# A change to a kernel

A Trainium2 kernel in raw Bass. Each change is traced through the code before it is run; then its result is given, and at the end why.

## The inputs

From the reference program:

~~~python
D_MODEL = 1024
BATCH = 1
SEQ = 512
DEPTH = 2
N_MIXERS = 2
N_POOL_LAYERS = (DEPTH + 1) // 2
N_ATTN_LAYERS = DEPTH // 2
POOL_WINDOWS = (2, 4, 8, 16)
N_POOL_GROUPS = len(POOL_WINDOWS)
POOL_GC = D_MODEL // N_POOL_GROUPS
HEAD_DIM = 64
N_HEADS = D_MODEL // HEAD_DIM
N_KV_HEADS = 4
N_GROUPS = N_HEADS // N_KV_HEADS
WINDOW = 128
BLOCK = 128
QKV_DIM = (N_HEADS + 2 * N_KV_HEADS) * HEAD_DIM
D_FF = 2816
CONV_W = 3
RMS_EPS = 1e-6
DEPTH_2 = 1
N_MIXERS_2 = 4
D_FF_2 = 4 * D_MODEL
CONV_KERNEL = 31
SHORT_CONV = 3
FOX_HEADS = 16
FOX_HEAD_DIM = D_MODEL // FOX_HEADS
Q_BLOCK = 128
GLA_HEADS = 4
GLA_DK = D_MODEL // 2
GLA_DV = D_MODEL
GLA_DK_HEAD = GLA_DK // GLA_HEADS
GLA_DV_HEAD = GLA_DV // GLA_HEADS
GLA_GATE_RANK = 16
GLA_TAU = 16.0
GLA_CHUNK = 64
_drawn_inputs = setup_inputs
def setup_inputs(seed=0):
    out = dict(first_inputs(seed))
    for name, value in second_inputs(seed + 1).items():
        if name != "x":
            out[name + "_2"] = value
    return out
def setup_inputs(seed=0):
    import zlib
    import numpy as np
    out = dict(_drawn_inputs(seed))
    spreads = {}
    factors = {'attn_b_qkv': 3.691,
     'attn_sinks': 3.156,
     'ffn_conv_b': 3.04,
     'a_b_in_2': 4.511,
     'a_ln_b_2': 5.132,
     'a_b_out_2': 3.093}
    for name, (base, spread) in spreads.items():
        noise = np.random.default_rng([zlib.crc32(name.encode()), seed]).standard_normal(out[name].shape)
        drawn = base * np.exp(spread * noise) if base else spread * noise
        out[name] = jnp.asarray(drawn.astype(out[name].dtype))
    for name, factor in factors.items():
        out[name] = (out[name] * factor).astype(out[name].dtype)
    return out
~~~

## The kernel

This version passes the check below. Parts that the changes do not touch are left out, as marked.

~~~python
from contextlib import ExitStack
import numpy as np
import concourse.bass as bass
from concourse import mybir
F32 = mybir.dt.float32
F32R = mybir.dt.float32r
ALU = mybir.AluOpType
ACT = mybir.ActivationFunctionType
AX_X = mybir.AxisListType.X
P = 128
D = 1024
T = 512
C = D // P
NBLK = T // P
EPS = 1e-6
WINDOWS = (2, 4, 8, 16)
PAD = max(WINDOWS)
HEADS, KV, HD = 16, 4, 64
# ... lines 19 to 21 left out
MLP_PARTS = (8, 8, 8, 8)
TAPS = 31
PE_TAPS = (6, 6, 8, 8, 12, 12, 20, 14)
SHIFTS = (2, 2, 4, 4, 4, 4, 4, 2)
APART = (0, C - 1)
GROUP = tuple(P // s for s in SHIFTS)
ROUNDS = tuple(n // s for n, s in zip(PE_TAPS, SHIFTS))
SPREAD = {s: (SHIFTS.index(s), C - SHIFTS[::-1].index(s)) for s in set(SHIFTS)}
# ... lines 30 to 44 stand in the diff
ADDED = tuple(e for e in LOW_AT if e not in POOL_LOW)
# ... lines 46 to 52 stand in the diff
MASKED = -1.0e30
OVERLAY = 17584
MIX_STEPS = 16
VEC_PARTS = [("pool_b", C), ("pool_scale", C), ("g_mix0", C), ("g_mix1", C), ("g_ffn0", C), ("g_ffn1", C),
             ("g_final", C), ("g_mix2", C), ("g_mlp2", C), ("b_qkv", 12), ("b_in", 2 * C), ("conv_b", C),
             ("ln_g", C), ("ln_b", C), ("b_out", C), ("sinks", HEADS), ("glu", 2 * FF_PAIRS * 8),
             ("conv_w", C * TAPS)]
VEC = {}
# ... lines 61 to 65 left out
CST_DIST, CST_INV, CST_ID = 0, 2 * P, 2 * P + PAD
CST_COLS = CST_ID + P
# ... lines 68 to 70 left out
STEPS = [(pr, n, ih) for pr in range(2) for n in range(NBLK) for ih in range(2)]
# ... lines 72 to 81 left out
class Phase:
    def __init__(self, name, weights, units, tiles, unit, chain):
        self.name, self.weights, self.units, self.tiles = name, weights, units, tiles
        self.unit, self.chain = unit, chain
        self.end_chain = chain + (2 * units if name == "pool" else units)
def plan(w):
    phases, unit, chain = {}, 0, 0
    def add(name, weights, units, tiles):
        nonlocal unit, chain
        phases[name] = ph = Phase(name, weights, units, tiles, unit, chain)
        unit, chain = unit + units, ph.end_chain
    def add_mlp(kind, parts, per_part):
# ... lines 94 to 97 left out
        for what, q in order:
            if what == "up":
                add(f"{kind}_up{q}", w[f"{kind}_up{q}"], per_part * parts[q], C)
# ... lines 101 to 128 left out
def build(nc, xT, vec_in, cst_in, w_in, out):
    ph, UNITS, CHAINS = plan(w_in)
    order = list(ph.values())
    with ExitStack() as ctx:
        def sb(name, shape, dt=F32, scope=ctx):
            return scope.enter_context(nc.sbuf_tensor(name, shape, dt))
        def sem(name):
            return ctx.enter_context(nc.semaphore(name))
# ... lines 137 to 166 left out
        with ExitStack() as own:
            hv = sb("hv", [P, C, T], F32, own)
            hc = sb("hc", [P, HC, TAPS - 1 + T], F32, own)
            dg = sb("dg", [P, DIAGS, max(ROUNDS), P], F32, own)
            tapped = sb("tapped", [P, PARTS, T], F32, own)
            shifted = sb("shifted", [P, 2, max(SHIFTS), max(PE_TAPS) - min(SHIFTS) + T], F32, own)
# ... lines 173 to 176 left out
        cst = sb("cst", [P, CST_COLS])
        ones = sb("ones", [P, P])
# ... lines 179 to 182 left out
        r1 = sb("r1", [P, T])
        rms = sb("rms", [P, T])
        rinv = sb("rinv", [P, T])
        ssum = sb("ssum", [P, 2, T])
        sq = sb("sq", [P, 2, T])
        u = sb("u", [P, 4, 2 + T])
        tmp = sb("tmp", [P, 4, T])
        gate = sb("gate", [P, 2, T])
        prod = sb("prod", [P, 2, T])
        bank = [ctx.enter_context(nc.psum_tensor(f"bank{b}", [P, T], F32)) for b in range(8)]
        acc = bank[0:4]
        norm = bank[4:6]
# ... lines 195 to 205 left out
        acc_free = sem("acc_free")
# ... lines 207 to 217 left out
        rms_ready = sem("rms_ready")
        rinv_ready = sem("rinv_ready")
# ... lines 220 to 258 left out
        conv_done = sem("conv_done")
        tapped_ready = sem("tapped_ready")
        tapped_steps = sem("tapped_steps")
        tap_steps = sem("tap_steps")
        late_steps = sem("late_steps")
        own_added = sem("own_added")
        hv_ready = sem("hv_ready")
        hv_squared = sem("hv_squared")
# ... lines 267 to 272 stand in the diff
        sqsum_done = sem("sqsum_done")
        ln_scaled = sem("ln_scaled")
        ln_silu = sem("ln_silu")
        ln_hi = sem("ln_hi")
        ln_lo = sem("ln_lo")
        stored = sem("stored")
        ident = cst[:, CST_ID:CST_ID + P]
        def v(name, e=0):
            return col(vec, VEC[name] + e)
        qb, qs = pbs, q_scale
        dist = cst[:, CST_DIST:CST_DIST + 2 * P]
        def own_taps(c):
            return range(PE_TAPS[c] + POOL_TAPS[c], TAPS - LATE_TAPS[c])
# ... lines 286 to 292 left out
        def wo_bank(j):
            kh, th, c = WO_HALVES[j]
            if kh == 1 and th == 1 and c >= 2:
                return bank[c]
            return acc[j % 2]
        def wait_wo_evicted(eng, j):
            if wo_unit_end(j):
                eng.wait_ge(acc_free, ph["wo"].chain + wo_ends(j))
# ... lines 301 to 308 stand in the diff
        GAIN = {"pool": "g_mix0", "ffn0": "g_ffn0", "qkv": "g_mix1", "ffn1": "g_ffn1", "mlp": "g_mlp2"}
        X = {"ffn0": 0, "qkv": C, "ffn1": 2 * C, "ain": 4 * C, "mlp": 5 * C}
        SS = {"ffn0": 1, "qkv": 10, "ffn1": 19, "ain": 36, "mlp": 36 + 17}
        SQ = {"ffn0": 0, "qkv": 8, "ffn1": 16, "ain": 32, "mlp": 48}
        ND = {"ffn0": 0, "qkv": 1, "ffn1": 2, "ain": 3, "mlp": 5}
        RR = {"pool": 0, "ffn0": 1, "qkv": 2, "ffn1": 3, "ain": 4, "mlp": 7}
        pair0, act0 = {}, {}
        pairs = acts = 0
# ... lines 317 to 334 left out
        def wait_low(eng, unit, passed=0):
            if isinstance(unit, int) and unit - ph["ain"].unit in POOL_LOW:
                eng.wait_ge(low_made, POOL_LOW.index(unit - ph["ain"].unit) + 1)
# ... lines 338 to 341 left out
        def passed(p):
            return len(OTHER_LOW) if p.unit > ph["aout"].unit else 0
# ... lines 344 to 347 left out
        def _(sp):
            def load(p, i, k):
                unit = p.unit + SLOTS * i + k
                if isinstance(unit, int) and unit < SLOTS:
                    free, at = None, unit - p.unit
                elif isinstance(i, int):
                    free, at = low_parts(unit - SLOTS), SLOTS * i + k
                else:
                    free, at = sp.snap(unit - SLOTS + 1 - passed(p)), sp.snap(SLOTS * i + k)
                if p.name == "ain":
                    at = at ^ 1
# ... lines 359 to 377 left out
            def load_pairs():
                w, i = VEC["conv_w"], CST_ID
                for shifts, (lo, hi) in SPREAD.items():
                    group, n = P // shifts, PAIR_TAPS[shifts]
                    ident = cst_in[0:group, i:i + group]
                    sp.dma_start(pair_id[shifts][:], bass.AP(ident.tensor, ident.offset,
                                                             [ident.ap[0], (0, shifts), (1, group)])).then_inc(pairs_loaded, 16)
# ... lines 385 to 388 left out
            def shift_hc(c):
                n, group = PE_TAPS[c] - SHIFTS[c] + T, GROUP[c]
                sp.wait_ge(hc_ready, c + 2)
                if c >= 2:
                    sp.wait_ge(conv_done, c - 1)
                for g in range(SHIFTS[c]):
                    window = hc[g * group:(g + 1) * group, c % HC, 0:n]
                    taps = bass.AP(window.tensor, window.offset, [window.ap[0], (1, SHIFTS[c]), (1, n)])
                    sp.dma_start(shifted[:, c % 2, g, 0:n], taps).then_inc(hc_shifted[c % 2], 16)
            def load_conv_stage():
                ain, aout = ph["ain"], ph["aout"]
# ... lines 400 to 428 left out
            for c in range(C):
                sp.wait_ge(acc_free, last.chain + c + 1)
# ... lines 431 to 433 left out
        def _(pool):
# ... lines 435 to 472 left out
            for m in range(2 * C):
                at = slice(m // C * 2 * P, (m // C + 1) * 2 * P)
# ... lines 475 to 506 left out
        def _(pe):
# ... lines 508 to 511 left out
            def chain(p, i, k, hi, lo):
# ... lines 513 to 515 left out
                for t in range(p.tiles):
                    w = slice(t * P, (t + 1) * P)
                    mm = three(acc[k][:], whi[:, k, w], wlo[:, k, w], hi[:, t, :], lo[:, t, :],
                               t == 0, t == p.tiles - 1)
                mm.then_inc(chain_done, 1)
            def first_chains(name, norm_name, n=2):
# ... lines 522 to 524 left out
                for t in range(C):
# ... lines 526 to 533 left out
                    for k in range(n):
                        mm = three(acc[k][:], whi[:, k, w], wlo[:, k, w], xh[:, t, :], xl[:, t, :],
# ... lines 536 to 569 left out
            def project_pooled(g):
# ... lines 571 to 576 left out
                for h in range(2):
# ... lines 578 to 582 left out
                    for e in range(2):
                        b = 2 * h + e
                        for t in range(2):
                            mm = nc.tensor.matmul(acc[n % 4][:, e * 2 * P:(e + 1) * 2 * P],
# ... lines 587 to 589 left out
            def token_sums():
                pe.wait_ge(all_summed, 1)
                for b in range(NBLK):
                    mm = nc.tensor.matmul(norm[0][:, 0:NBLK], square_of(4)[:, b * P:(b + 1) * P], pick[:, b, :],
                                          start=(b == 0), stop=(b == NBLK - 1))
                mm.then_inc(sqsum_done, 1)
            def window_mean(c):
# ... lines 597 to 599 left out
                if c in (4, 5):
                    pe.wait_ge(acc_free, c + 3)
# ... lines 602 to 604 left out
                for b in range(NBLK):
                    n = min(P + WINDOWS[g] - 1, T - b * P)
                    mm = nc.tensor.matmul(bank[BAND_BANKS[c]][:, b * P:b * P + n], zT[:, g, b, w], mixed[:, b, g, 0:n],
                                          start=(b == 0), stop=(b == NBLK - 1), skip_group_check=True)
                mm.then_inc(mean_ready, 1)
# ... lines 610 to 625 left out
            def scores(s):
# ... lines 627 to 631 left out
                for i in range(2):
                    for half in range(2):
                        rows = slice(HD * half, HD * (half + 1))
                        mm = nc.tensor.matmul(acc[2 + half][:, i * 2 * P + k0:(i + 1) * 2 * P],
# ... lines 636 to 638 left out
                mm.then_inc(scores_done, 1)
            def transposes(s):
# ... lines 641 to 644 left out
                for b in range(keys(n) // P, 2):
                    for j in range(REP):
                        mm = nc.tensor.transpose(bank[4 + b][:, j * P:(j + 1) * P],
                                                 prob[:, s % 3, j, b * P:(b + 1) * P], ident)
                mm.then_inc(pT_done, 1)
            def values(s):
# ... lines 651 to 656 left out
                for half in range(2):
                    for b in range(b0, 2):
                        for i in range(2):
                            j = 2 * half + i
                            mm = nc.tensor.matmul(bank[6][HD * i:HD * (i + 1), half * P:(half + 1) * P],
                                                  vt[:, n - 1 + b, pr, HD * half:HD * (half + 1)],
                                                  pT[:, s % 2, b, j * P:(j + 1) * P], start=(b == b0), stop=(b == 1))
                mm.then_inc(pv_done, 1)
            def value_transposes(pr):
# ... lines 666 to 668 left out
                for n in range(NBLK):
                    mm = nc.tensor.transpose(bank[7][:, n * P:(n + 1) * P],
                                             qkvT[:, 10 + pr, n * P:(n + 1) * P], ident)
                mm.then_inc(vT_done, 1)
            def qkv_tile(x):
                u, t = FIRST_UNITS + x // C, x % C
                k, w = u % SLOTS, slice(t * P, (t + 1) * P)
                if t == 0:
                    pe.wait_ge(lo_done, p.unit + u + 1)
                    pe.wait_ge(acc_free, p.chain + u - 1)
                mm = three(acc[u % 2][:], whi[:, k, w], wlo[:, k, w], xh[:, t, :], xl[:, t, :], t == 0, t == C - 1)
                if t == C - 1:
                    mm.then_inc(chain_done, 1)
            def wo_tile(x):
# ... lines 683 to 686 left out
                w = slice((4 * (c % 2) + t) * P, (4 * (c % 2) + t + 1) * P)
                last_pass = kh == 1 and th == 1
                at = wo_bank(j)
                if t == 0:
                    pe.wait_ge(lo_done, unit + 1)
                    pe.wait_ge(o_lo, 8 * kh + 4 * th + 4)
                    if j < 2:
                        pe.wait_ge(acc_free, wo.chain - 1 + j)
# ... lines 695 to 698 left out
                mm = three(at[:, 0:2 * P], whi[:, k, w], wlo[:, k, w], ohi[:, 4 * kh + t, tok_],
                           olo[:, 4 * kh + t, tok_], t == 0, t == 3)
                if t == 3:
                    mm.then_inc(chain_done if wo_unit_end(j) else wo_done, 1)
# ... lines 703 to 712 left out
            chain(p, 0, 2, xh, xl)
            chain(p, 0, 3, xh, xl)
            pe.wait_ge(cst_loaded, 16)
            value_transposes(0)
            chain(p, 1, 0, xh, xl)
            chain(p, 1, 1, xh, xl)
# ... lines 719 to 725 left out
                if s <= last:
                    scores(s)
                if s >= 3:
                    values(s - 3)
                dense(s, QKV_SLOT_TILES if s else QKV_SLOT_TILES - BEFORE_SCORES)
            for x in wo_left:
                wo_tile(x)
            wait_wo_evicted(pe, len(WO_HALVES) - C + 3)
# ... lines 734 to 754 stand in the diff
                pe.wait_ge(hv_ready, c + 1)
                pe.wait_ge(hv_squared, c + 1)
                for j, x in enumerate((hv[:, c, :], sq[:, c % 2, :])):
# ... lines 758 to 765 stand in the diff
                for k in (2 * (c % 2), 2 * (c % 2) + 1) if c else ():
                    chain(p, c // 2, k, xh, xl)
                if c >= 1:
# ... lines 769 to 797 stand in the diff
                w = slice(t * P, (t + 1) * P)
                pe.wait_ge(ln_hi, t + 1)
                for k in range(LN_UNITS):
                    nc.tensor.matmul(acc[k][:], whi[:, k, w], yhi[:, t, :], start=(t == 0), stop=False)
                    nc.tensor.matmul(acc[k][:], wlo[:, k, w], yhi[:, t, :], start=False, stop=False)
                pe.wait_ge(ln_lo, t + 1)
                for k in range(LN_UNITS):
                    mm = nc.tensor.matmul(acc[k][:], whi[:, k, w], ylo[:, t, :], start=False, stop=(t == C - 1))
                    if t == C - 1:
                        mm.then_inc(chain_done, 1)
            for k in range(LN_UNITS, p.units):
                chain(p, k // SLOTS, k % SLOTS, yhi, ylo)
            feed_forward("mlp", MLP_PARTS)
        @block.scalar
        def _(act):
            def split_hi(base, i, k, tiles=KT):
                if isinstance(i, int) and base + SLOTS * i + k >= UNITS:
                    return
                s, unit = k % SLOTS, base + SLOTS * i + k
                act.wait_ge(w_loaded[s], loads(base, i, k))
                if not (isinstance(unit, int) and unit < SLOTS):
                    act.wait_ge(chain_done, used(unit - SLOTS))
                nc.scalar.activation(whi[:, s, 0:tiles * P], raw[:, s, 0:tiles * P], ACT.Copy)\
                    .then_inc(hi_done, 1)
            def prepare(name, c, buf, reads_done):
# ... lines 823 to 830 left out
                nc.scalar.activation(row(xh, c), row(res, c), ACT.Copy, scale=gain).then_inc(xh_ready, 1)
                if name == "ain":
                    x = prod if buf else sq
# ... lines 834 to 836 left out
                else:
                    nc.scalar.activation(sq[:, buf, :], row(res, c), ACT.Square).then_inc(sq_ready, 1)
            def root(name, which=0):
                act.wait_ge(norm_done, ND[name] + 1)
                nc.scalar.activation(rms[:], norm[which][:], ACT.Sqrt, scale=1.0 / D, bias=eps[:, 0:1])\
                    .then_inc(rms_ready, 1)
            def finish(name, norm_name, reads_done):
                p = ph[name]
                def step(i):
                    for k in range(SLOTS):
                        if not (name == "aout" and isinstance(i, int) and i == 0 and k == 0):
                            split_hi(p.unit, i, k + AHEAD)
                        act.wait_ge(acc_free, p.chain + SLOTS * i + k + 1)
# ... lines 850 to 855 left out
            def ffn_up(name, layer, buf, first, buffer_free):
                p = ph[name]
                pair_base, act_base, q0 = pair0[name], act0[name], pair0[name] % FF_PAIRS
                def step(i):
                    for b in range(2):
                        pair = pair_base + 2 * i + b
                        for j in range(2):
# ... lines 863 to 870 left out
                            act.wait_ge(acc_free, p.chain + SLOTS * i + k + 1)
# ... lines 872 to 914 left out
            act.dma_start(cst[:], cst_in).then_inc(cst_loaded, 16)
# ... lines 916 to 920 left out
            def square(c):
                if c == 0:
                    act.wait_ge(x_half, 16)
                if c % 2 == 0:
                    act.wait_ge(x_in[c // 2], 16)
                nc.scalar.activation(square_of(c), res[:, c, :], ACT.Square).then_inc(squared, 1)
            def weigh_pooled(g):
                act.wait_ge(w_loaded[g], 16)
                nc.scalar.activation(wg[:, g, 0, :].rearrange("p (o n) -> p o n", o=2),
                                     raw[:, g, 0:4 * P].rearrange("p (o t n) -> p o t n", o=2, t=2)[:, :, 0, :],
                                     ACT.Copy, scale=v("g_mix0", 2 * g)).then_inc(hi_done, 1)
# ... lines 932 to 955 left out
            act.wait_ge(sqsum_done, 1)
            nc.scalar.activation(rms4[:], norm[0][:, 0:NBLK], ACT.Sqrt, scale=1.0 / D, bias=eps[:, 0:1])\
                .then_inc(rms_ready, 1)
            act.wait_ge(rinv_ready, 1)
# ... lines 960 to 970 left out
            def qkv_out(u):
                m = QKV_ORDER[u]
                act.wait_ge(acc_free, p.chain + u + 1)
# ... lines 974 to 980 left out
            def copy_v(pr):
                act.wait_ge(vT_done, pr + 1)
                nc.scalar.activation(vt[:, :, pr, :], bank[7][:].rearrange("p (n d) -> p n d", n=NBLK),
                                     ACT.Copy).then_inc(v_ready, 1)
# ... lines 985 to 1004 left out
            def prepare_half(m):
                th, c = divmod(m, C)
                at = slice(th * 2 * P, (th + 1) * 2 * P)
# ... lines 1008 to 1010 left out
                nc.scalar.activation(xh[:, c, at], res[:, c, at], ACT.Copy, scale=v("g_ffn1", c)).then_inc(xh_ready, 1)
                nc.scalar.activation(sq[:, m % 2, at], res[:, c, at], ACT.Square).then_inc(sq_ready, 1)
# ... lines 1013 to 1022 left out
            for s in range(last + 4):
# ... lines 1024 to 1031 left out
                for m in SPLIT_SLOT.get(s, ()):
                    split_hi(p.unit, 0, m)
# ... lines 1034 to 1038 left out
            for m in range(2 * (last + 4 - HALF_SLOT), 2 * C):
                if m in (C + 1, C + 3, C + 5):
                    split_hi(wo.unit, 0, C + (m - C) // 2)
# ... lines 1042 to 1044 left out
            def products(c, ks):
                for k in ks:
                    n = sum(POOL_TAPS[:c]) + k
                    if n >= PARTS:
                        m = n - PARTS
                        cm = next(j for j in range(C) if m < sum(POOL_TAPS[:j + 1]))
                        act.wait_ge(tapped_steps, sum(POOL_TAPS[:cm]) - cm + max(m - sum(POOL_TAPS[:cm]), 1))
# ... lines 1052 to 1056 left out
            def negate_high(e):
                act.wait_ge(hi_done, p.unit + e + 1)
                nc.scalar.activation(wlo[:, e % SLOTS, :], whi[:, e % SLOTS, :].bitcast(F32), ACT.Copy, scale=-1.0)\
                    .then_inc(low_negated, 1)
            def square(c):
                act.wait_ge(hv_ready, c + 1)
                if c >= 2:
                    act.wait_ge(stats_done, c - 1)
                nc.scalar.activation(sq[:, c % 2, :], hv[:, c, :], ACT.Square).then_inc(hv_squared, 1)
            def sigmoid(c):
                act.wait_ge(acc_free, p.chain + 2 * c + 1)
                nc.scalar.activation(gate[:, c % 2, :], tmp[:, 2 * (c % 2), :], ACT.Sigmoid,
                                     bias=v("b_in", C + c)).then_inc(sig_ready, 1)
            split_hi(p.unit, 0, AHEAD)
            act.wait_ge(rinv_ready, 6)
            nc.scalar.activation(rms[:], rinv[:], ACT.Sqrt, scale=1.0 / D, bias=eps[:, 1:2])\
                .then_inc(rms_ready, 1)
            nc.scalar.activation(r1[:], norm[0][:], ACT.Sqrt, scale=1.0 / D, bias=eps[:, 0:1])\
                .then_inc(rms_ready, 1)
            sigmoid(0)
            split_hi(p.unit, 0, AHEAD + 1)
            for c in range(C):
                act.wait_ge(hc_ready, c + 2)
# ... lines 1080 to 1085 stand in the diff
                    products(c, range(GATE_PRODUCTS, POOL_TAPS[c]))
                else:
                    products(c, range(2, POOL_TAPS[c]))
                if c < C - 2:
                    e = 2 * (c + AHEAD) - (c == 0)
                    split_hi(p.unit, 0, e)
                    sigmoid(c + 1)
                    if e in ADDED:
                        negate_high(e)
                    for e in range(2 * (c + AHEAD) + (c > 0), min(2 * (c + AHEAD) + 2, 2 * C + 1)):
# ... lines 1096 to 1111 stand in the diff
            for c in range(C):
                act.wait_ge(ln_scaled, c + 1)
                nc.scalar.activation(yhi[:, c, :], hv[:, c, :], ACT.Silu, scale=v("ln_g", c), bias=v("ln_b", c))\
                    .then_inc(ln_hi, 1)
                nc.scalar.activation(hv[:, c, :], hv[:, c, :], ACT.Silu, scale=v("ln_g", c), bias=v("ln_b", c))\
                    .then_inc(ln_silu, 1)
            finish("aout", "mlp", ph["ain"].end_chain)
            feed_forward("mlp", MLP_PARTS, None, None)
        @block.vector
        def _(dve):
            V = nc.vector
            def split_lo(base, i, k, tiles=KT):
# ... lines 1124 to 1127 left out
                V.tensor_tensor(wlo[:, s, 0:tiles * P], raw[:, s, 0:tiles * P],
                                whi[:, s, 0:tiles * P].bitcast(F32), ALU.subtract).then_inc(lo_done, 1)
            def prepare(name, c):
                gain = col(gfm, c) if name == "ain" else v(GAIN[name], c)
                dve.wait_ge(xh_ready, X[name] + c + 1)
                V.scalar_tensor_tensor(row(xl, c), row(res, c), gain, row(xh, c).bitcast(F32),
                                       op0=ALU.mult, op1=ALU.subtract).then_inc(xl_ready, 1)
            def invert(name, k0):
                dve.wait_ge(rms_ready, RR[name] + 1)
                V.reciprocal(rinv[:], rms[:]).then_inc(rinv_ready, 1)
                if name in SS:
                    V.memset(ssum[:], 0.0).then_inc(ssum_ready, 1)
                dve.wait_ge(rinv_ready, k0)
            def add_residual(p, i, k):
                c = SLOTS * i + k
                dve.wait_ge(chain_done, p.chain + c + 1)
                V.tensor_tensor(row(res, c), acc[k][:], row(res, c), ALU.add).then_inc(acc_free, 1)
            def finish(name, norm_name, out_bias=None):
                p = ph[name]
                def step(i):
                    for k in range(SLOTS):
                        c = SLOTS * i + k
                        if out_bias:
                            V.scalar_tensor_tensor(row(res, c), row(res, c), v("g_final", c), r1[:],
                                                   op0=ALU.mult, op1=ALU.mult).then_inc(x2_ready, 1)
                            dve.wait_ge(x2_ready, c + 1)
                            dve.wait_ge(chain_done, p.chain + c + 1)
                            V.scalar_tensor_tensor(row(res, c), acc[k][:], v(out_bias, c), row(res, c),
                                                   op0=ALU.add, op1=ALU.add).then_inc(acc_free, 1)
                        else:
                            add_residual(p, i, k)
                        if not (name == "aout" and isinstance(i, int) and i == 0 and k == 0):
# ... lines 1160 to 1169 left out
            def ffn_up(name, layer, buf, first, rinv_count):
                p = ph[name]
                pair_base, act_base, q0 = pair0[name], act0[name], pair0[name] % FF_PAIRS
                def step(i):
                    for b in range(2):
# ... lines 1175 to 1180 left out
                        for j in range(2):
                            k = 2 * b + j
                            dve.wait_ge(chain_done, p.chain + SLOTS * i + k + 1)
                            V.tensor_tensor(u[:, k, 2:2 + T], acc[k][:], rinv[:], ALU.mult).then_inc(acc_free, 1)
                        if opening:
                            split_lo(p.unit, i, 1 + AHEAD)
                        for shift, done, before in ((1, tap1_done, tap2_done), (0, tap0_done, tap1_done)):
                            for j in range(2):
                                k = 2 * b + j
                                dve.wait_ge(before, 2 * pair + j + 1)
                                V.scalar_tensor_tensor(tmp[:, k, :], u[:, k, shift:shift + T],
                                                       col(vec, par + 4 * j + shift), tmp[:, k, :],
                                                       op0=ALU.mult, op1=ALU.add).then_inc(done, 1)
# ... lines 1194 to 1203 left out
            def mlp_up(name, buf, first, rinv_count):
                p, act_base = ph[name], act0[name]
                def step(i):
                    for k in range(SLOTS):
# ... lines 1208 to 1211 left out
                        dve.wait_ge(chain_done, p.chain + SLOTS * i + k + 1)
                        V.tensor_tensor(u[:, k, 2:2 + T], acc[k][:], rinv[:], ALU.mult).then_inc(acc_free, 1)
                        dve.wait_ge(acc_free, p.chain + SLOTS * i + k + 1)
                        V.scalar_tensor_tensor(tmp[:, k, :], u[:, k, 2:2 + T], 0.0, u[:, k, 2:2 + T],
                                               op0=ALU.max, op1=ALU.mult).then_inc(prod_ready, 1)
# ... lines 1217 to 1329 left out
            def qkv_evict(u):
                dve.wait_ge(chain_done, p.chain + u + 1)
                if u >= SLOTS:
                    dve.wait_ge(qkv_ready, u - SLOTS + 1)
                V.tensor_tensor(tmp[:, u % SLOTS, :], acc[u % SLOTS if u < FIRST_UNITS else u % 2][:], rinv[:],
                                ALU.mult).then_inc(acc_free, 1)
            def front(s):
# ... lines 1337 to 1350 left out
                at = VEC["sinks"] + 8 * pr
                sinks = vec[:, at:at + 8].rearrange("p (h i) -> p h i", h=2)[:, :, 2 * ih:2 * ih + 2]
                V.tensor_scalar(stat[:, 1, s, :], stat[:, 0, s, :], -1.0, None, ALU.mult).then_inc(max_steps, 1)
                V.tensor_tensor(stat[:, 2, s, :].rearrange("p (h i) -> p h i", h=2), sinks,
                                stat[:, 0, s, :].rearrange("p (h i) -> p h i", h=2), ALU.subtract).then_inc(max_steps, 1)
            def denominators(s):
                dve.wait_ge(exp_done, s + 1)
                V.tensor_tensor(stat[:, 4, s, :], stat[:, 3, s, :], stat[:, 4, s, :], ALU.add).then_inc(den_steps, 1)
                dve.wait_ge(den_steps, 2 * s + 1)
                V.reciprocal(stat[:, 5, s, :], stat[:, 4, s, :]).then_inc(den_steps, 1)
            def out_lo(s):
                dve.wait_ge(o_hi, s + 1)
                V.tensor_tensor(o_at(olo, s), bank[6][:, 0:2 * P].rearrange("p (j q) -> p j q", j=2),
                                o_at(ohi, s).bitcast(F32), ALU.subtract).then_inc(o_lo, 1)
            def prepare_half(m):
                th, c = divmod(m, C)
                at = slice(th * 2 * P, (th + 1) * 2 * P)
                dve.wait_ge(xh_ready, X["ffn1"] + m + 1)
                V.scalar_tensor_tensor(xl[:, c, at], res[:, c, at], v("g_ffn1", c), xh[:, c, at].bitcast(F32),
                                       op0=ALU.mult, op1=ALU.subtract).then_inc(xl_ready, 1)
            def wo_add(j):
                kh, th, c = WO_HALVES[j]
                if wo_unit_end(j):
                    dve.wait_ge(chain_done, wo.chain + wo_ends(j))
                else:
                    dve.wait_ge(wo_done, j + 1 - wo_ends(j))
                at = wo_bank(j)
                half = res[:, c, th * 2 * P:(th + 1) * 2 * P]
                V.tensor_tensor(half, at[:, 0:2 * P], half, ALU.add)\
                    .then_inc(acc_free if wo_unit_end(j) else wo_free, 1)
# ... lines 1381 to 1423 left out
            def own_tap(c, n, k):
                x, w = hc[:, c % HC, k:k + T], v("conv_w", c * TAPS + k)
                at = taps[:] if c in APART else bank[6 + c % 2][:]
                if n == 0:
                    if c >= 2 and c not in APART:
                        dve.wait_ge(hv_ready, c - 1)
                    V.tensor_scalar(at, x, w, None, ALU.mult).then_inc(tap_steps, 1)
                    return
                dve.wait_ge(tap_steps, sum(len(own_taps(j)) for j in range(c)) + n)
                V.scalar_tensor_tensor(hv[:, c, :] if c in APART and n == len(own_taps(c)) - 1 else at, x, w, at,
                                       op0=ALU.mult, op1=ALU.add).then_inc(tap_steps, 1)
            def late_tap(c, n, k):
                x, w, at = hc[:, c % HC, k:k + T], v("conv_w", c * TAPS + k), bank[6 + c % 2][:]
                if n == 0:
                    dve.wait_ge(conv_done, c + 1)
                else:
                    dve.wait_ge(late_steps, sum(LATE_TAPS[:c]) + n)
                V.scalar_tensor_tensor(at, x, w, at, op0=ALU.mult, op1=ALU.add).then_inc(late_steps, 1)
            def diagonals(c):
                if c >= DIAGS:
                    dve.wait_ge(conv_done, c - DIAGS + 1)
                if c == 0:
                    dve.wait_ge(pairs_loaded, 16 * sum(s * s + 1 for s in SPREAD))
                shifts, rounds, group = SHIFTS[c], ROUNDS[c], GROUP[c]
                shape = [P, rounds, shifts, group]
                w = pair_w[shifts][:, :, c - SPREAD[shifts][0], 0:shifts * (rounds - 1) + 1:shifts]
                V.tensor_tensor(dg[:, c % DIAGS, 0:rounds].rearrange("p q (g n) -> p q g n", g=shifts),
# ... lines 1451 to 1456 stand in the diff
                if c in APART:
                    dve.wait_ge(tap_steps, sum(len(own_taps(j)) for j in range(c + 1)))
                    V.tensor_tensor(hv[:, c, :], part, hv[:, c, :], ALU.add).then_inc(own_added, 1)
                    part = hv[:, c, :]
                    dve.wait_ge(own_added, APART.index(c) + 1)
                dve.wait_ge(late_steps, sum(LATE_TAPS[:c + 1]))
                dve.wait_ge(conv_done, c + 1)
                V.tensor_tensor(hv[:, c, :], bank[6 + c % 2][:], part, ALU.add).then_inc(hv_ready, 1)
            def evict(c, j):
                k = 2 * (c % 2) + j
                dve.wait_ge(chain_done, p.chain + 2 * c + j + 1)
                if j and c - 1 in APART:
                    dve.wait_ge(tap_steps, sum(len(own_taps(e)) for e in range(c)))
                V.tensor_tensor(taps[:] if j else tmp[:, k, :], acc[k][:], rinv[:], ALU.mult).then_inc(acc_free, 1)
            def gated(c):
                evict(c, 1)
                dve.wait_ge(sig_ready, c + 1)
                dve.wait_ge(acc_free, p.chain + 2 * c + 2)
                if c >= HC:
                    dve.wait_ge(tapped_ready, sum(POOL_TAPS[:c - HC + 1]))
                    dve.wait_ge(conv_done, c - HC + 1)
                V.scalar_tensor_tensor(hc[:, c % HC, TAPS - 1:TAPS - 1 + T], taps[:], v("b_in", c),
                                       gate[:, c % 2, :], op0=ALU.add, op1=ALU.mult).then_inc(hc_ready, 1)
                dve.wait_ge(hc_ready, c + 2)
            for c in range(C):
                if c == 0:
                    split_lo(p.unit, 0, AHEAD)
                    dve.wait_ge(norm_done, ND["ain"] + 2)
                    V.tensor_scalar(rinv[:], norm[0][:], EPS, None, ALU.mult).then_inc(rinv_ready, 1)
                    dve.wait_ge(rinv_ready, 5)
                    V.tensor_tensor(rinv[:], norm[1][:], rinv[:], ALU.add).then_inc(rinv_ready, 1)
                    V.memset(ssum[:], 0.0).then_inc(ssum_ready, 1)
                    dve.wait_ge(rms_ready, RR["ain"] + 1)
                    V.reciprocal(rinv[:], rms[:]).then_inc(rinv_ready, 1)
                    dve.wait_ge(rinv_ready, 7)
# ... lines 1492 to 1499 left out
                split_at = [next(n for n in range(rounds) if issued[n] >= m) for m in (1, 5)]
                gate_at = next((n for n in range(rounds) if issued[n] >= GATE_AT), rounds - 1)
                for n in range(rounds):
                    for j in range(2):
                        if n == split_at[j] and c < C - 1 and (c or j) and 2 * c + j + AHEAD not in OTHER_LOW:
                            split_lo(p.unit, 0, 2 * c + j + AHEAD)
                    if n == gate_at and c < C - 1:
# ... lines 1507 to 1539 stand in the diff
            V.tensor_scalar(safe, var, 0.0, EPS, op0=ALU.max, op1=ALU.add).then_inc(moments, 1)
# ... lines 1541 to 1557 stand in the diff
            finish("aout", "mlp", out_bias="b_out")
            feed_forward("mlp", MLP_PARTS, None, None, 10)
def _units(w):
    k, n = w.shape
    return np.ascontiguousarray(w.reshape(k // P, P, n // P, P).transpose(2, 1, 0, 3).reshape(n // P, P, k))
def _cols(v_):
    return v_.reshape(-1, P).T
def kernel(**inputs):
# ... lines 1566 to 1571 left out
    for layer in range(2):
        wi = a["ffn_w_in"][layer].reshape(D, 2, FF_PAIRS, P).transpose(0, 2, 1, 3).reshape(D, -1)
        at = 0
        for q, n in enumerate(FF_PARTS):
            w[f"ffn{layer}_up{q}"] = _units(wi[:, 2 * at * P:2 * (at + n) * P])
            w[f"ffn{layer}_down{q}"] = _units(a["ffn_w_out"][layer][at * P:(at + n) * P])
            at += n
# ... lines 1579 to 1586 left out
    w["ain"] = _units(a["a_w_in_2"][0].reshape(D, 2, C, P).transpose(0, 2, 1, 3).reshape(D, -1))
    w["aout"] = _units(a["a_w_out_2"][0])
    at = 0
    for q, n in enumerate(MLP_PARTS):
        w[f"mlp_up{q}"] = _units(a["mlp_w1_2"][0][:, at * P:(at + n) * P])
        w[f"mlp_down{q}"] = _units(a["mlp_w2_2"][0][at * P:(at + n) * P])
        at += n
    glu = np.stack([*a["ffn_conv_w"].transpose(1, 0, 2), a["ffn_conv_b"]], axis=1)
    glu = glu.reshape(2, 4, 2, FF_PAIRS, P).transpose(4, 0, 3, 2, 1).reshape(P, -1)
    parts = {
# ... lines 1597 to 1602 left out
        "sinks": np.broadcast_to(a["attn_sinks"][0], (P, HEADS)), "glu": glu,
# ... lines 1604 to 1609 left out
    cst = np.ascontiguousarray(np.concatenate([near, inv, np.eye(P, dtype=np.float32)], axis=1))
# ... lines 1611 to 1619 left out
~~~

## The check

Each version is built for the chip and then run in the instruction-level simulator with its race detector on. The run must end, and the outputs must be finite and agree with the reference within bounds. A version can fail by a data race, a semaphore race, a deadlock, NaN or inf, wrong values, a read of memory that it has not written, or a refusal by the build. The simulator fills memory that was never written with NaN and refuses most reads of bytes that still belong to an earlier tile.

## Change 1, to the kernel above

~~~diff
--- before.py
+++ after.py
@@ -30,15 +30,19 @@
 PAIR_TAPS = {s: max(n for n, e in zip(PE_TAPS, SHIFTS) if e == s) - s + 1 for s in SPREAD}
 QUADRANT = P // 4
 GATE_AT = 8
+STATS_AFTER = 2
+COLLECT_AT = 3
 LAST_DIAGONALS = 5
+R1_CHUNKS = (3, 4, 5, 6)
+R1_AT = 3
 DIAGS = 2
-POOL_TAPS = (11, 10, 10, 9, 9, 9, 8, 6)
+POOL_TAPS = (11, 10, 10, 9, 9, 9, 7, 6)
 LATE_TAPS = (2, 8, 10, 12, 9, 7, 0, 0)
 LATE_START = (2, 2, 2, 0, 0, 0, 0, 0)
 PARTS = 9
 GATE_PRODUCTS = 6
 HC = 3
-LOW_AT = {6: (0, 7), 7: (0, 9), 8: (1, 5), 9: (1, 7), 10: (2, 5), 11: (2, 7), 12: (3, 5), 13: (3, 7), 14: (4, 5), 15: (4, 7), 16: (5, 6), 17: (7, 5), 18: (7, 5),
+LOW_AT = {6: (0, 7), 7: (0, 9), 8: (1, 5), 9: (1, 7), 10: (2, 5), 11: (2, 7), 12: (3, 5), 13: (3, 7), 14: (4, 5), 15: (4, 7), 16: (5, 6), 17: (7, 1), 18: (7, 3),
           19: (7, 5)}
 OTHER_LOW = tuple(LOW_AT)
 POOL_LOW = (6, 7, 8, 9)
@@ -46,7 +50,7 @@
 SLOTS = 4
 AHEAD = 3
 WARM = 8
-LN_FILL = (1, 6, 11)
+LN_FILL = (2, 3, 5)
 LN_UNITS = 3
 BAND_BANKS = (4, 5, 6, 7, 2, 3, 4, 5)
 KT = 8
@@ -267,6 +271,9 @@
         stats_done = sem("stats_done")
         sums_out = sem("sums_out")
         moments = sem("moments")
+        feature_sums = sem("feature_sums")
+        r1_parts = sem("r1_parts")
+        ln_centred = sem("ln_centred")
         spread_ready = sem("spread_ready")
         spread_done = sem("spread_done")
         ln_mult = sem("ln_mult")
@@ -301,8 +308,8 @@
             else:
                 eng.wait_ge(wo_free, j + 1 - wo_ends(j))
         token_sums_of = tmp[:, 1, :]
-        scales_on_diagonal = tmp[:, 3, :]
-        offsets_on_diagonal = gate[:, 0, :]
+        means_on_diagonal = tmp[:, 3, :]
+        scales_on_diagonal = gate[:, 0, :]
         def square_of(c):
             return sq[:, c] if c < 2 else tmp[:, c - 2] if c < 6 else gate[:, c - 6]
         NORMS = ["pool", "ffn0", "qkv", "ffn1", "ain", "mlp"]
@@ -734,21 +741,27 @@
             feed_forward("ffn1", FF_PARTS)
             p = ph["ain"]
             def convolve(c):
+                for q in range(ROUNDS[c]):
+                    convolve_round(c, q)
+            def convolve_round(c, q):
                 b, group = c % 2, GROUP[c]
+                if q == 0:
+                    wait_convolve(c, b)
+                for g in range(SHIFTS[c]):
+                    rows, at = slice(g * group, (g + 1) * group), SHIFTS[c] * q
+                    mm = nc.tensor.matmul(bank[6 + b][rows, :], dg[:, c % DIAGS, q, rows],
+                                          shifted[:, b, g, at:at + T],
+                                          start=(q == 0 and c in APART), stop=(q == ROUNDS[c] - 1),
+                                          skip_group_check=True)
+                if q == ROUNDS[c] - 1:
+                    mm.then_inc(conv_done, 1)
+            def wait_convolve(c, b):
                 pe.wait_ge(hc_shifted[b], 16 * sum(SHIFTS[b:c + 1:2]))
                 pe.wait_ge(diag_ready, c + 1)
                 if c >= 2:
                     pe.wait_ge(hv_ready, c - 1)
                 if c not in APART:
                     pe.wait_ge(tap_steps, sum(len(own_taps(e)) for e in range(c + 1)))
-                for q in range(ROUNDS[c]):
-                    for g in range(SHIFTS[c]):
-                        rows, at = slice(g * group, (g + 1) * group), SHIFTS[c] * q
-                        mm = nc.tensor.matmul(bank[6 + b][rows, :], dg[:, c % DIAGS, q, rows],
-                                              shifted[:, b, g, at:at + T],
-                                              start=(q == 0 and c in APART), stop=(q == ROUNDS[c] - 1),
-                                              skip_group_check=True)
-                mm.then_inc(conv_done, 1)
             def statistics(c):
                 if c == 0:
                     pe.wait_ge(rms_ready, RR["ain"] + 2)
@@ -758,8 +771,21 @@
                     for h in range(2):
                         rows, at = slice((2 * j + h) * QUADRANT, (2 * j + h + 1) * QUADRANT), slice(h * T // 2, (h + 1) * T // 2)
                         mm = nc.tensor.matmul(norm[0][rows, at], ones[:, 0:QUADRANT], x[:, at],
-                                              start=(c == 0), stop=(c == C - 1))
+                                              start=(c == 0), stop=(c == C - 2))
                 mm.then_inc(stats_done, 1)
+            moments_at = acc[3][:, 0:2 * NBLK]
+            def sums_by_token():
+                pe.wait_ge(acc_free, ph["aout"].chain)
+                pe.wait_ge(sums_out, 1)
+                for b in range(NBLK):
+                    i = CST_ID + QUADRANT * (b // 2)
+                    nc.tensor.matmul(moments_at[:, 2 * b:2 * b + 2], token_sums_of[:, b * P:(b + 1) * P],
+                                     cst[:, i:CST_ID + P:2 * QUADRANT], start=(b == 0), stop=False, skip_group_check=True)
+            def last_sums(j, x):
+                for b in range(NBLK):
+                    mm = nc.tensor.matmul(moments_at[:, 2 * b + j:2 * b + j + 1], x[:, b * P:(b + 1) * P], ones[:, 0:1],
+                                          start=False, stop=True, skip_group_check=True)
+                mm.then_inc(feature_sums, 1)
             for c in range(C):
                 if c == 0:
                     first_chains("ain", "ain")
@@ -769,29 +795,29 @@
                     convolve(c - 1)
                 if c >= 3:
                     statistics(c - 3)
-            convolve(C - 1)
-            for c in range(C - 3, C):
-                statistics(c)
+            statistics(C - 3)
+            for q in range(ROUNDS[C - 1]):
+                convolve_round(C - 1, q)
+                if q == STATS_AFTER:
+                    statistics(C - 2)
+                if q == ROUNDS[C - 1] - 2:
+                    sums_by_token()
             def fill(n):
                 for _ in range(n):
-                    nc.tensor.matmul(acc[3][:, 0:P], ones[:], ones[:], start=True, stop=True)
+                    nc.tensor.matmul(acc[2][:, 0:P], ones[:], ones[:], start=True, stop=True)
             p = ph["aout"]
-            pe.wait_ge(acc_free, p.chain)
             fill(LN_FILL[0])
-            pe.wait_ge(sums_out, 1)
-            for b in range(NBLK):
-                i = CST_ID + QUADRANT * (b // 2)
-                mm = nc.tensor.matmul(norm[1][:, 2 * b:2 * b + 2], token_sums_of[:, b * P:(b + 1) * P],
-                                      cst[:, i:CST_ID + P:2 * QUADRANT], start=True, stop=True)
-            mm.then_inc(sqsum_done, 1)
-            fill(LN_FILL[1])
-            for j, spread in enumerate((scales_on_diagonal, offsets_on_diagonal)):
+            pe.wait_ge(hv_ready, C)
+            last_sums(0, hv[:, C - 1, :])
+            pe.wait_ge(hv_squared, C)
+            last_sums(1, sq[:, (C - 1) % 2, :])
+            for j, spread in enumerate((means_on_diagonal, scales_on_diagonal)):
                 pe.wait_ge(spread_ready, j + 1)
                 for b in range(NBLK):
                     mm = nc.tensor.matmul(bank[6 + j][:, b * P:(b + 1) * P], ones[:], spread[:, b * P:(b + 1) * P],
                                           start=True, stop=True)
                 mm.then_inc(spread_done, 1)
-            fill(LN_FILL[2])
+                fill(LN_FILL[1 + j])
             for k in range(LN_UNITS):
                 wait_low(pe, p.unit + k)
             for t in range(C):
@@ -1080,6 +1106,8 @@
                 products(c, range(2))
                 if 2 <= c < C - 1:
                     square(c - 2)
+                if c == C - 1:
+                    square(c - 2)
                 if c + 1 == C - 1:
                     products(c, range(2, GATE_PRODUCTS))
                     sigmoid(c + 1)
@@ -1096,16 +1124,18 @@
                         split_hi(p.unit, 0, e)
                         if e in ADDED:
                             negate_high(e)
-                if c == C - 1:
-                    square(c - 2)
-                for e in (17, 18, 19) if c == C - 1 else ():
-                    split_hi(p.unit, 0, e)
-                    negate_high(e)
+                if c == C - 2:
+                    split_hi(p.unit, 0, 17)
+                    negate_high(17)
+            square(C - 2)
+            split_hi(p.unit, 0, 18)
+            negate_high(18)
             nc.scalar.activation(eps[:, 4:5], eps[:, 0:1], ACT.Sqrt)
-            square(C - 2)
+            act.wait_ge(stats_done, C - 1)
+            nc.scalar.activation(token_sums_of, norm[0][:], ACT.Copy).then_inc(sums_out, 1)
+            split_hi(p.unit, 0, 19)
+            negate_high(19)
             square(C - 1)
-            act.wait_ge(stats_done, C)
-            nc.scalar.activation(token_sums_of, norm[0][:], ACT.Copy).then_inc(sums_out, 1)
             act.wait_ge(moments, 4)
             nc.scalar.activation(rms[:, 4 * NBLK:5 * NBLK], rms[:, 3 * NBLK:4 * NBLK], ACT.Sqrt).then_inc(rms_ready, 1)
             nc.scalar.activation(eps[:, 4:5], eps[:, 0:1], ACT.Silu)
@@ -1451,6 +1481,10 @@
                                 pair_id[shifts][:].rearrange("p (q g n) -> p q g n", q=1, g=1).broadcast_to(shape),
                                 w.rearrange("p g (q n) -> p q g n", n=1).broadcast_to(shape), ALU.mult)\
                     .then_inc(diag_ready, 1)
+            def invert_residual(n):
+                at = r1[:, n * P:(n + 1) * P]
+                dve.wait_ge(rms_ready, RR["ain"] + 2)
+                V.reciprocal(at, at).then_inc(rinv_ready if n == NBLK - 1 else r1_parts, 1)
             def collect(c):
                 part = prod[:, c % 2, :]
                 dve.wait_ge(tapped_steps, sum(POOL_TAPS[:c + 1]) - c - 1)
@@ -1507,33 +1541,40 @@
                         evict(c + 1, 0)
                     if n == LAST_DIAGONALS and c == C - 2:
                         diagonals(C - 1)
+                    if n == R1_AT and c in R1_CHUNKS:
+                        invert_residual(R1_CHUNKS.index(c))
+                    if n == COLLECT_AT and c == C - 1:
+                        collect(C - 2)
                     if n < len(own):
                         own_tap(c, n, own[n])
                     if 0 <= n - LATE_START[c] < len(late):
                         late_tap(c - 1, n - LATE_START[c], late[n - LATE_START[c]])
                 if c == C - 2:
                     gated(C - 1)
-                if c:
+                if 0 < c < C - 1:
                     collect(c - 1)
             collect(C - 1)
-            dve.wait_ge(rms_ready, RR["ain"] + 2)
-            V.reciprocal(r1[:], r1[:]).then_inc(rinv_ready, 1)
             def low(c):
                 dve.wait_ge(ln_silu, c + 1)
                 V.tensor_tensor(ylo[:, c, :], hv[:, c, :], yhi[:, c, :].bitcast(F32), ALU.subtract)\
                     .then_inc(ln_lo, 1)
-            def spread_out(at, e):
+            def spread_out(at, per_token):
                 V.tensor_tensor(at.rearrange("p (b q) -> p b q", b=NBLK),
                                 ident.rearrange("p (o q) -> p o q", o=1).broadcast_to([P, NBLK, P]),
-                                rinv[:, e:e + NBLK].rearrange("p (b o) -> p b o", o=1).broadcast_to([P, NBLK, P]),
+                                per_token.rearrange("p (b o) -> p b o", o=1).broadcast_to([P, NBLK, P]),
                                 ALU.mult).then_inc(spread_ready, 1)
-            sums = norm[1][:, 0:2 * NBLK].rearrange("p (b s) -> p s b", s=2)
+            def centre(c):
+                dve.wait_ge(spread_done, 1)
+                V.tensor_tensor(hv[:, c, :], hv[:, c, :], bank[6][:], ALU.subtract).then_inc(ln_centred, 1)
+            sums = acc[3][:, 0:2 * NBLK].rearrange("p (b s) -> p s b", s=2)
             mean, mean_sq, var, safe, std = (rms[:, e * NBLK:(e + 1) * NBLK] for e in range(5))
-            dve.wait_ge(sqsum_done, 2)
+            dve.wait_ge(feature_sums, 1)
             V.tensor_scalar(mean, sums[:, 0, :], 1.0 / D, None, ALU.mult).then_inc(moments, 1)
             dve.wait_ge(moments, 1)
+            spread_out(means_on_diagonal, mean)
             V.tensor_tensor(mean_sq, mean, mean, ALU.mult).then_inc(moments, 1)
             dve.wait_ge(moments, 2)
+            dve.wait_ge(feature_sums, 2)
             V.scalar_tensor_tensor(var, sums[:, 1, :], 1.0 / D, mean_sq, op0=ALU.mult, op1=ALU.subtract)\
                 .then_inc(moments, 1)
             dve.wait_ge(moments, 3)
@@ -1541,17 +1582,14 @@
             dve.wait_ge(rms_ready, RR["mlp"])
             V.reciprocal(rinv[:, 0:NBLK], std).then_inc(rinv_ready, 1)
             dve.wait_ge(rinv_ready, 9)
-            spread_out(scales_on_diagonal, 0)
-            V.scalar_tensor_tensor(rinv[:, NBLK:2 * NBLK], mean, -1.0, rinv[:, 0:NBLK],
-                                   op0=ALU.mult, op1=ALU.mult).then_inc(moments, 1)
-            dve.wait_ge(moments, 5)
-            spread_out(offsets_on_diagonal, NBLK)
+            spread_out(scales_on_diagonal, rinv[:, 0:NBLK])
+            centre(0)
             for c in range(C):
-                dve.wait_ge(spread_done, 1)
-                V.tensor_tensor(hv[:, c, :], bank[6][:], hv[:, c, :], ALU.mult).then_inc(ln_mult, 1)
                 dve.wait_ge(spread_done, 2)
-                dve.wait_ge(ln_mult, c + 1)
-                V.tensor_tensor(hv[:, c, :], bank[7][:], hv[:, c, :], ALU.add).then_inc(ln_scaled, 1)
+                dve.wait_ge(ln_centred, c + 1)
+                V.tensor_tensor(hv[:, c, :], bank[7][:], hv[:, c, :], ALU.mult).then_inc(ln_scaled, 1)
+                if c + 1 < C:
+                    centre(c + 1)
                 if c:
                     low(c - 1)
             low(C - 1)
~~~

### Trace

1. Hunks in order.
   - Constants: `STATS_AFTER`, `COLLECT_AT`, `R1_CHUNKS`, `R1_AT` are new. `POOL_TAPS[6]` goes from 8 to 7, and `LOW_AT` moves 17 and 18 to (7,1) and (7,3). `LN_FILL` changes.
   - Semaphores `feature_sums`, `r1_parts` and `ln_centred` are new.
   - `tmp[:, 3]` now holds means and `gate[:, 0]` scales.
   - PE: `convolve` is split into rounds. `statistics` stops at chunk 6. `sums_by_token` and `last_sums` write `acc[3][:, 0:8]`, and fills go to `acc[2]`.
   - ACT: squares and splits 17 to 19 move, and `token_sums_of` is written after `stats_done` 7.
   - DVE: `r1` is inverted in four chunks, and `collect(6)` moves inside iteration 7. The moments come from `acc[3]`, then centre, then scale.

2. Tap counts. `own_taps(6)` is `range(20+7, 31)`, 4 taps where there were 3. All waits use sums over `POOL_TAPS` and `len(own_taps)`, so they follow. `LOW_AT` names no position in chunk 6, and (7,1), (7,3) and (7,5) lie inside 6 Pool taps. The Pool lines that use them are left out.

3. Does the PE order deadlock at the tail? `ROUNDS[7]` is 14//2 = 7. PE runs `statistics(5)`, rounds 0 to 2, `statistics(6)`, rounds 3 to 5, `sums_by_token`, round 6. `statistics(5)` needs `hv_squared` 6, given by `square(5)` early in ACT's c=7. That needs `hv_ready` 6 from `collect(5)` at the end of DVE's c=6. `statistics(6)` needs `hv_ready` 7 from `collect(6)` at n=3 of c=7, which needs `conv_done` 7. PE gives that in iteration 7, before the tail. `late_steps` through chunk 6 is 48, reached in c=6. `square(6)` needs `stats_done` 5, already met. No cycle.

4. Does `sums_by_token` close a cycle? It waits `sums_out` 1, from ACT after `stats_done` 7. Statistics 0 to 6 give seven increments, and the seventh is issued before `sums_by_token`. ACT before it has `split_hi` 18, which reuses unit 14's slot, whose chain finished long before. `acc_free` at `aout.chain` comes from `gated(7)` on DVE at c=6. It closes.

5. ACT split order: 16 is split at c=5 (`2*(5+3)` = 16), the inner range(17, 17) is empty, 17 is split at c=6, then 18 and 19. `negate_high(17)` waits `hi_done` for 17. Slot 1 was unit 13, whose chain was evicted before `hc_ready` 8. Good.

6. Is `r1` complete before use? R1_CHUNKS 3 to 6 each reach n=3, since late taps of chunks 2 to 5 number 10, 12, 9 and 7. All four chunks are inverted. The last gives `rinv_ready` 8, and the later reciprocal gives 9, which matches `dve.wait_ge(rinv_ready, 9)`. The first three increment `r1_parts`, which no printed line waits on. The Trainium skill's ScalarE/VectorE queue rule is strict FIFO, and many later DVE completions are awaited before `finish` reads `r1`, including `rinv_ready` 9. A later completion stands behind the chunks.

7. `token_sums_of` is `tmp[:, 1]`, now written while `own_tap(7)` may still run in `taps`. The evictions print `taps[:] if j else tmp[:, k, :]` with k 0 or 2, so printed uses of `tmp` at this stage miss index 1. The definition of `taps` is left out; its `[:]` use looks like its own tensor. No fault shown.

8. Accumulation bits in `acc[3]`. `start=(b == 0)` clears the bank in all quadrants once. For b=1..3 the bits of columns 2b, 2b+1 are clear, so those writes overwrite. `last_sums` has start False and adds onto set bits. By the Trainium skill's PSUM page this is the allowed form for groups on disjoint columns. `cst` columns with step 64 give two each: offsets 0, 64 or 32, 96. The quadrant rows (2j+h)*32 match. The values are sound.

9. Who touches bank 3 during the last sums? PE:
   `last_sums(0, hv[:, C - 1, :])` ends with `.then_inc(feature_sums, 1)`, value 1. Then come `pe.wait_ge(hv_squared, C)` and `last_sums(1, ...)`, four matmuls into columns 1, 3, 5, 7 of `acc[3]`.
   DVE: `dve.wait_ge(feature_sums, 1)` then `V.tensor_scalar(mean, sums[:, 0, :], ...)`, which reads columns 0, 2, 4, 6 of `acc[3]`, all 128 partitions. Are these two ordered?

10. Test every path. PE's only wait between the groups is `hv_squared` 8, which comes from ACT's `square(7)`. That waits `hv_ready` 8 and `stats_done` 6, and nothing of DVE's after `collect(7)`. The mean read increments `moments`, which PE does not await there. PE's first wait that depends on it is `spread_ready` 1, after `last_sums(1)`. In the other direction DVE waits only for `feature_sums` 1, and asks for 2 only before `var`. So with `hv_squared` 8 arriving around the time `feature_sums` reaches 1, PE writes bank 3 while DVE reads bank 3 in the same quadrants. The columns are disjoint, but the Trainium skill's PSUM page says a TensorE write and a VectorE read in one bank and quadrant collide whatever the addresses, and that software must guard by bank. No line closes this.

11. How close in time? `square(7)` and `last_sums(0)` both start from `hv_ready` 8. ACT's squaring of 512 columns and four fp32 matmuls of one column end at unrelated moments, so no latency separates them safely either. The unordered pair exists on every build, though the exact overlap depends on timing.

12. Remaining places. The mean diagonal goes to bank 6, last read by `collect(6)`; the scales go to bank 7, last read by `collect(7)`, and `spread_ready` stands behind both. `centre` reads bank 6 while PE writes bank 7: different banks. `var` waits `feature_sums` 2 and `moments` 2. ACT's `moments` 4 counts mean, mean_sq, var, safe. Unit 3 of aout later writes `acc[3]` after `spread_ready` 2, behind the `var` read. The fills in `acc[2]` follow the `acc_free` wait. `ln_centred` reaches c+1 before each scaling.

13. Weighing: the order, counts, values and deadlock checks close. The one open pair is the DVE mean read of `acc[3]` against PE's `last_sums(1)` in the same bank, unordered on every schedule. The forecast is that the race detector reports this PSUM bank conflict before any output is compared; the remaining doubt is whether disjoint columns are let through.

Verdict before the run: it fails with a data race (chance of passing: 24 in 100).

### Result

The version failed with a data race.

~~~text
PsumBankConflict: PSUM bank conflict (core 0): DVE READ(bank3) and the earlier PE WRITE(bank3) both use PSUM bank 3, partitions 0-31, and nothing orders them: the earlier instruction is PE instruction #4730 and engine DVE is only synchronized with PE instructions through #4726.
Prior Instruction I-5168 :  PE Matmult out=[dt.float32@bank3_set+7:[[512, 128], [1, 1]]] in=[dt.float32@ones_set:[[128, 128], [1, 1]], dt.float32@sq_set+896:[[1024, 128], [1, 128]]] start_tensor_calc=False stop_tensor_calc=True tile_size=(128, 128) tile_position=(0, 0)  update:S[feature_sums]++1
Current Instruction I-11485 : DVE TensorScalarPtr wait:S[feature_sums]>=1 out=[dt.float32@rms_set:[[512, 128], [1, 4]]] in=[dt.float32@bank3_set:[[512, 128], [2, 4]], 0.0009765625] op0=AluOpType.mult reverse0=False op1=AluOpType.bypass reverse1=False apply_transpose=False is_tensor_scalar_addr=False is_scalar_tensor_tensor=False is_tensor_tensor_scan=False negate_second_output=False  update:S[moments]++1
~~~

## Trying a fix

Steps 9 and 10 found this fault. DVE I-11485, waiting only for `feature_sums` 1, reads `bank3` for `mean`; PE I-5168 from `last_sums(1, ...)`, instruction #4730, writes it, while DVE knows PE only through #4726. A repair must hold these squares' sums until the read ends; `moments` 1 marks that.

~~~diff
--- before.py
+++ after.py
@@ -811,4 +811,5 @@
             last_sums(0, hv[:, C - 1, :])
             pe.wait_ge(hv_squared, C)
+            pe.wait_ge(moments, 1)
             last_sums(1, sq[:, (C - 1) % 2, :])
             for j, spread in enumerate((means_on_diagonal, scales_on_diagonal)):
~~~

PE now starts `last_sums(1, ...)` only after the `mean` read has completed, and the `var` read already waits for `feature_sums` 2, so both orders on bank 3 close. `moments` 1 depends only on `feature_sums` 1, so no cycle arises, and its later increments follow the counted one. The remaining risk is a hidden fault in the tail, such as the `r1` chunks whose `r1_parts` nobody awaits or the moved low splits in left-out lines; that weighs less than the evident cure. Chance of passing: 85 in 100.

The patched version passed the check.

The run confirms that the patch cures the fault: `pe.wait_ge(moments, 1)` orders the `mean` read before the second sums. It gives up only the overlap of these two. "A repair must hold these squares' sums" is too strong: the `mean` read could instead wait for `feature_sums` 2, which orders it after all writes of both groups. "nobody awaits" holds: change 1 brings in `r1_parts`, and no line of its diff waits on it. The patched version was not run on a chip.

## Why change 1 failed

The deciding rule is in the message and in the Trainium skill's PSUM page: a bank is guarded per bank and quadrant, not per column.

The starting kernel put the layer norm's sums by token in `norm[1]` and had DVE wait for `sqsum_done` 2, raised by the last matmul, before reading.

By that page a chip is harmed too whenever the accesses overlap: it raises an error and colliding reads mostly return wrong data. Not run on a chip.

The trace in hindsight. The forecast was right. Steps 9 and 10 decided it, and they hold. Step 13's doubt, whether disjoint columns are let through, is settled: the message names the pair although the columns differ. Step 2 leaves the Pool lines unseen, step 6 takes the trip counts of a loop whose `rounds` line is left out, and step 7 rests on the unseen definition of `taps`; the patched version passed with all three unchanged.

To carry over. When a change signals a reader after part of a PSUM bank's writes, check that the read and each of the producer's remaining writes to that bank and quadrant are ordered, even when the columns are disjoint: either the write waits for the read, or the read waits for the write.
